# A change to a kernel

A Trainium2 kernel in raw Bass. Each change is traced through the code before it is run; then its result is given, and at the end why.

## The inputs

From the reference program:

~~~python
D_MODEL = 1024
BATCH = 1
SEQ = 128
DEPTH = 2
DEC_BATCH = 1
DEC_SEQ = 256
PAST_LEN = 128
GRID_W = 64
N_MIXERS = 2
N_MLSTM_LAYERS = (DEPTH + 1) // 2
N_ATTN_LAYERS = DEPTH // 2
EPS = 1e-6
M_HEADS = 4
M_DQK = D_MODEL // (2 * M_HEADS)
M_DV = D_MODEL // M_HEADS
M_CHUNK = 128
M_CONV_W = 3
M_QK_DIM = 2 * M_HEADS * M_DQK
M_V_DIM = M_HEADS * M_DV
M_IN_DIM = M_QK_DIM + M_V_DIM + M_V_DIM + 4 * M_HEADS
M_F_BIAS_LO = 3.0
M_F_BIAS_HI = 6.0
A_HEADS = 16
A_KV_HEADS = 4
A_HEAD_DIM = D_MODEL // A_HEADS
A_ROPE_AXIS = A_HEAD_DIM // 2
ROPE_THETA = 10000.0
Q_BLOCK = 128
A_QKV_DIM = (A_HEADS + 2 * A_KV_HEADS) * A_HEAD_DIM
P_HEADS = 8
P_NKEYS = 128
P_NEXPERTS = P_NKEYS * P_NKEYS
P_DKEY = 256
P_TOPK = 16
P_TOKEN_BLOCK = 128
kernel_name = 'hybrid_mlstm_gqa_peer_diffusion_step'
~~~

The reference program's inputs, by name, type and shape:

~~~text
x_prompt: float32 [1, 128, 1024]
x_sample: float32 [1, 256, 1024]
state_mlstm_C: float32 [1, 1, 2, 4, 128, 256]
state_mlstm_n: float32 [1, 1, 2, 4, 128]
state_mlstm_m: float32 [1, 1, 2, 4]
cache_attn_k: float32 [1, 1, 4, 128, 64]
cache_attn_v: float32 [1, 1, 4, 128, 64]
c: float32 [1, 1024]
c_ctx: float32 [1024]
ada_w: float32 [2, 1024, 6144]
ada_b: float32 [2, 6144]
norm_g: float32 [2, 2, 1024]
final_g: float32 [1024]
mlstm_w_in: float32 [1, 1024, 3088]
mlstm_conv_w: float32 [1, 3, 1024]
mlstm_conv_b: float32 [1, 1024]
mlstm_gate_b: float32 [1, 16]
mlstm_head_g: float32 [1, 1024]
mlstm_w_out: float32 [1, 1024, 1024]
attn_w_qkv: float32 [1, 1024, 1536]
attn_q_g: float32 [1, 64]
attn_k_g: float32 [1, 64]
attn_w_out: float32 [1, 1024, 1024]
peer_w_q: float32 [2, 1024, 2048]
peer_subkeys: float32 [2, 8, 2, 128, 128]
peer_u: float32 [2, 16384, 1024]
peer_v: float32 [2, 16384, 1024]
~~~

## The kernel

This version passes the check below. Parts that the changes do not touch are left out, as marked.

~~~python
import concourse.bass as bass
from concourse import mybir
from contextlib import ExitStack
import numpy as np
F32 = mybir.dt.float32
U32 = mybir.dt.uint32
ALU = mybir.AluOpType
ACT = mybir.ActivationFunctionType
AX = mybir.AxisListType
P = 128
D = 1024
KC = D // P
EPS = 1e-6
DEPTH = 2
MH, DQK, DV = 4, 128, 256
KSCALE = DQK ** -0.5
AH, AKV, HD = 16, 4, 64
ASCALE = HD ** -0.5
QKV = (AH + 2 * AKV) * HD
PH, NKEYS, TOPK = 8, 128, 16
NSETS = 2 * PH
EXPERTS = NKEYS * NKEYS
SLOTS = PH * TOPK
GS = 4
GROUPS = SLOTS // GS
RING = 3
WC = 256
WRING = 3
BANKS = 6
NEG = -1.0e30
BLOCKS = {"P": [0], "S": [1, 2]}
COND = [0, 1, 1]
# ... lines 33 to 39 left out
NSMALL = _at
def plan():
    def mlstm(g):
        nb = len(BLOCKS[g])
        yield from (("NORM", 0, 0, b) for b in BLOCKS[g])
        yield from (("MLQK", g, h) for h in range(2))
        yield from (("MLV", g, h) for h in range(2))
        yield ("MLG", g)
        for d in range(2):
            order = list(range(nb))[::1 - 2 * d]
            for n, b in enumerate(order):
                yield ("MLA", g, d, b)
                yield ("MLB", g, d, b)
                if g == "P" or n < nb - 1:
                    yield ("MLC", g, d, b)
        yield ("MLN", g)
        yield from (("MLO", g, h) for h in range(2))
        yield ("T2", 0, g)
        yield from (("OUT", 0, g, h) for h in range(2))
    def attention(g):
        nb = len(BLOCKS[g])
        yield from (("NORM", 1, 0, b) for b in BLOCKS[g])
        yield from (("AQKV", g, h) for h in range(3))
        if g == "S":
            yield ("AC", g)
        yield from (("AN", g, b) for b in range(nb))
        yield from (("AT", g, b) for b in range(nb))
        yield from (("AS", g, b, kv) for b in range(nb) for kv in range(AKV))
        yield ("T2", 1, g)
        yield from (("OUT", 1, g, h) for h in range(2))
    def prep(l, g):
        yield from (("NORM", l, 1, b) for b in BLOCKS[g])
        yield from (("PQ", l, g, q) for q in range(4))
        for b in range(len(BLOCKS[g])):
            yield ("PS", l, g, b)
            yield from (("PT", l, g, b, q) for q in range(4))
            yield from (("PC", l, g, b, q) for q in range(2))
            yield ("PG", l, g, b)
    def spread(l, b, steps):
        steps = list(steps)
        done = 0
        for n, s in enumerate(steps):
            upto = (GROUPS - 2) * n // len(steps)
            if upto > done:
                yield ("GROUPS", l, b, done, upto)
                done = upto
            yield s
        yield ("GROUPS", l, b, done, GROUPS)
        yield ("FIN", l, b)
    yield ("MOD", 0, 0)
    yield ("INIT",)
    yield from (("MOD", 0, q) for q in range(1, 3))
    yield from mlstm("P")
    yield from prep(0, "P")
    yield from spread(0, 0, [*mlstm("S"), *prep(0, "S")])
    yield from spread(0, 1, [*(("MOD", 1, q) for q in range(3)), *attention("P"), *prep(1, "P")])
    yield from spread(0, 2, [])
    yield from spread(1, 0, [*attention("S"), *prep(1, "S")])
    yield ("YOUT", 0)
    yield from spread(1, 1, [])
    yield ("YOUT", 1)
    yield from spread(1, 2, [])
    yield ("YOUT", 2)
PLAN = list(plan())
PLAN[0], PLAN[1] = PLAN[1], PLAN[0]
def psum_tiles(s):
    k = s[0]
    nb = len(BLOCKS[s[1]]) if len(s) > 1 and s[1] in ("P", "S") else 0
    if k == "MOD":
        return "D" * 8
    if k == "NORM":
        return "AD"
    if k == "MLQK":
        return "AAAA"
    if k in ("MLV", "MLO", "AQKV"):
        return "A" * (2 * nb)
    if k == "MLG":
        return "DD"
    if k == "MLA":
        return "DDA"
    if k == "MLB":
        return "AD" * MH if s[1] == "S" else "D" * MH
    if k == "MLC":
        return "D" * (1 + MH)
    if k == "T2":
        return "A" * (2 * len(BLOCKS[s[2]]) + 2)
    if k == "OUT":
        return "D" * (2 * len(BLOCKS[s[2]]))
    if k == "PQ":
        return "AAAA"
    if k == "PS":
        return "DDDDAA"
    if k == "AC":
        return "A"
    if k == "AT":
        return "AAA"
    if k == "AS":
        return "AAAADDDDD"
    if k in ("FIN", "YOUT"):
        return "AA"
    return ""
def weight_tiles(s, A):
    k = s[0]
    def cols(w, first, n, per):
        w = w.rearrange("(k p) n -> p k n", p=P)
        return [(w[:, :, (first + j) * WC:(first + j + 1) * WC], per * (j + 1) - 1) for j in range(n)]
    if k == "MOD":
        w = A["ada_w"][s[1]].rearrange("(p k) n -> p k n", p=P)
        return [(w[:, :, (8 * s[2] + j) * WC:(8 * s[2] + j + 1) * WC], j) for j in range(8)]
    if k == "MLQK":
        return cols(A["mlstm_w_in"][0], 2 * s[2], 2, 2)
    if k == "MLV":
        return cols(A["mlstm_w_in"][0], 4 + 2 * s[2], 2, len(BLOCKS[s[1]]))
    if k == "MLO":
        return cols(A["mlstm_w_in"][0], 8 + 2 * s[2], 2, len(BLOCKS[s[1]]))
    if k == "AQKV":
        return cols(A["attn_w_qkv"][0], 2 * s[2], 2, len(BLOCKS[s[1]]))
    if k == "OUT":
        w = A["mlstm_w_out"] if s[1] == 0 else A["attn_w_out"]
        return cols(w[0], 2 * s[3], 2, len(BLOCKS[s[2]]))
    if k == "PQ":
        return cols(A["peer_w_q"][s[1]], 2 * s[3], 2, 2)
    if k == "PS":
        return [(A["subkeys"][s[1]].rearrange("p (k n) -> p k n", k=KC), 3)]
    return []
ACT_ENDS = ("INIT", "MLQK")
def dve_ends(s):
    return s[0] in ("MLV", "MLG", "MLB", "MLN", "MLO", "OUT", "PT", "PC", "PG", "AN", "FIN", "YOUT") \
        or (s[0] == "MOD" and s[2] != 1)
def trunk(nc, A, O):
    ctx = ExitStack()
    with ctx:
        def sb(name, shape, dt=F32):
            return ctx.enter_context(nc.sbuf_tensor(name, shape, dt))
        def sem(name):
            return ctx.enter_context(nc.semaphore(name))
# ... lines 176 to 183 left out
        gate = sb("gate", [P, 3, SLOTS])
        act_in = sb("act_in", [P, RING, GS])
        act_out = sb("act_out", [P, RING, GS])
        wv = sb("wv", [P, RING, GS])
        cs = sb("cs", [P, KC, 2])
        modT = sb("modT", [P, DEPTH, 48, 2])
        gain = sb("gain", [P, DEPTH, 2, KC, 2])
        st = sb("st", [P, 256])
        ARENA = 8448
        arena = sb("arena", [P, ARENA])
        def cst(name):
            a, n = SMALL[name]
            return small[:, a:a + n]
        ident, ones = cst("ident"), cst("ones")
# ... lines 198 to 200 left out
        ada_b = cst("ada_b").rearrange("p (l n) -> p l n", l=DEPTH)
        conv_w = cst("conv_w").rearrange("p (f j) -> p f j", j=3)
        w_gate = cst("w_gate").rearrange("p (k n) -> p k n", k=KC)
        def area(at, *shape):
            n = 1
            for v in shape:
                n *= v
            assert at + n <= ARENA, (at, shape)
            a = arena[:, at:at + n]
            if len(shape) == 2:
                a = a.rearrange("p (a b) -> p a b", b=shape[1])
            if len(shape) == 3:
                a = a.rearrange("p (a b c) -> p a b c", b=shape[1], c=shape[2])
            return a, at + n
        xn, at = area(0, D)
# ... lines 216 to 221 left out
        W = xn[:, 0:512].rearrange("p (h n) -> p h n", n=P)
        WT = xn[:, 512:1024].rearrange("p (h n) -> p h n", n=P)
# ... lines 224 to 235 left out
        sc, at = area(at, NSETS, NKEYS)
        cand, at = area(at, PH // 2, TOPK * TOPK)
        top1 = Nflat[:, 0:256].rearrange("p (s k) -> p s k", k=TOPK)
        i1f = Nflat[:, 256:512].rearrange("p (s k) -> p s k", k=TOPK)
        topc = Nflat[:, 512:640].rearrange("p (s k) -> p s k", k=TOPK)
        pij = Nflat[:, 640:896].rearrange("p (a s) -> p a s", a=2)
        i1u = xn[:, 0:256].bitcast(U32).rearrange("p (s k) -> p s k", k=TOPK)
        posu = xn[:, 256:384].bitcast(U32).rearrange("p (s k) -> p s k", k=TOPK)
        piju = xn[:, 384:640].bitcast(U32).rearrange("p (a s) -> p a s", a=2)
        e12 = xn[:, 640:896].rearrange("p (a s) -> p a s", a=2)
        def cols(a, n):
            return st[:, a:a + n]
# ... lines 248 to 257 left out
        mpp = cols(220, 4)
        smx, nsmx, rsum, rrs = cols(224, 4), cols(228, 4), cols(232, 4), cols(236, 4)
        gsum, grec = cols(240, 8), cols(248, 8)
        gtmp = sb("gtmp", [P, 4, 32])
        gates_all = gtmp[:, 0].rearrange("p (b n) -> p b n", b=2)
        acc = ctx.enter_context(nc.psum_tensor("acc", [P, D], F32))
        banks = [ctx.enter_context(nc.psum_tensor(f"bank{i}", [P, 512], F32)) for i in range(BANKS)]
# ... lines 265 to 267 left out
        tile_full = sem("tile_full")
        freed = {"A": sem("act_emptied_tile"), "D": sem("dve_emptied_tile")}
        act_step, dve_step = sem("act_step"), sem("dve_step")
# ... lines 271 to 277 left out
        dots, gelus, weighted, diags, summed = sem("dots"), sem("gelus"), sem("weighted"), sem("diags"), sem("summed")
        sum_read, y_done, stored = sem("sum_read"), sem("y_done"), sem("stored")
        def places(eng, chain):
            owner, seen = [], {}
            count = {"A": 0, "D": 0}
            place = {"first": 0, "acts": 0, "dves": 0, "step": None, "chain": 0}
            def begin(s, with_tensor=True):
                if place["step"] is not None:
                    place["acts"] += place["step"][0] in ACT_ENDS
                    place["dves"] += dve_ends(place["step"])
                place["first"] = len(owner)
                before = dict(count)
                for e in psum_tiles(s):
                    count[e] += 1
                    owner.append((e, count[e]))
                place["step"] = s
                if with_tensor and place["first"]:
                    eng.wait_ge(tile_full, place["first"])
                if before["A"]:
                    eng.wait_ge(freed["A"], before["A"])
                if place["acts"]:
                    eng.wait_ge(act_step, place["acts"])
                if before["D"]:
                    eng.wait_ge(freed["D"], before["D"])
                if place["dves"]:
                    eng.wait_ge(dve_step, place["dves"])
            def open_tile(j):
                n = place["first"] + j
                if n >= BANKS:
                    e, c = owner[n - BANKS]
                    eng.wait_ge(freed[e], c)
                return banks[n % BANKS]
            def full_tile(j):
                n = place["first"] + j
                eng.wait_ge(tile_full, n + 1)
                return banks[n % BANKS]
            def emptied(j):
                e, c = owner[place["first"] + j]
                eng.wait_ge(freed[e], c)
            def next_of(sem, k=1):
                key = id(sem)
                seen[key] = seen.get(key, 0) + k
                eng.wait_ge(sem, seen[key])
            def note(ins):
                ins.then_inc(chain, 1)
                place["chain"] += 1
            def settle():
                if place["chain"]:
                    eng.wait_ge(chain, place["chain"])
            def link(ins):
                note(ins)
                settle()
            return begin, open_tile, full_tile, emptied, next_of, note, settle, link
        def tok(b):
            return slice(b * P, (b + 1) * P)
        GORDER = [(0, 0), (0, 1), (0, 2), (1, 0), (1, 1), (1, 2)]
        def run_groups(eng, s, body):
            _, l, b, lo, hi = s
            base = GORDER.index((l, b)) * GROUPS
            g = lo
            if g == 0:
                body(base, 0, base % RING, True, (base // RING))
                g = 1
            whole = (hi - g) // RING
            if whole >= 2:
                with eng.Fori(0, whole) as i:
                    for k in range(RING):
                        n = base + g + k
                        body(i * RING + n, i * (RING * GS) + (g + k) * GS, n % RING, False, i + n // RING)
                g += whole * RING
            for k in range(g, hi):
                n = base + k
                body(n, k * GS, n % RING, False, n // RING)
        block = ctx.enter_context(nc.Block())
        @block.sync
        def _(sp):
            sp.dma_start(small[:], A["small"]).then_inc(inputs_in, 16)
            sp.dma_start(x[:, 0, :], A["x_prompt"][0]).then_inc(inputs_in, 16)
            sp.dma_start(x[:, 1:3, :], A["x_sample"][0].rearrange("(b p) n -> p b n", p=P)).then_inc(inputs_in, 16)
            tiles, free_at, n = 0, [], 0
            for s in PLAN:
                for src, last in weight_tiles(s, A):
                    if n >= WRING:
                        sp.wait_ge(tile_full, free_at[n - WRING])
                    sp.dma_start(wt[:, n % WRING, :].rearrange("p (k n) -> p k n", k=KC), src)\
                        .then_inc(w_in[n % WRING], 16)
                    free_at.append(tiles + last + 1)
                    n += 1
                tiles += len(psum_tiles(s))
        @block.gpsimd
        def _(pool):
            for n, (l, b) in enumerate(GORDER):
                pool.wait_ge(experts_chosen, n + 1)
                for g in range(n * GROUPS, (n + 1) * GROUPS):
                    if g >= RING:
                        pool.wait_ge(summed, g - RING + 1)
                    for j in range(GS):
                        r = (g % RING) * GS + j
                        slot = (g - n * GROUPS) * GS + j
                        nc.gpsimd.indirect_dma_start(
                            out=rows[:, r, :], out_offset=None, in_=A["uv"],
                            in_offset=bass.IndirectOffsetOnAxis(ap=eidx[:, b, slot:slot + 1], axis=0))\
                            .then_inc(rows_in[r], 16)
        @block.tensor
        def _(pe):
            begin, open_tile, full_tile, emptied, next_of, note, settle, link = places(pe, None)
            used = [0]
            def mm(out, lhsT, rhs, start, stop):
                return nc.tensor.matmul(out, lhsT, rhs, start=start, stop=stop)
            def weights():
                n = used[0]
                used[0] += 1
                pe.wait_ge(w_in[n % WRING], 16 * (n // WRING + 1))
                return wt[:, n % WRING, :].rearrange("p (k n) -> p k n", k=KC)
            def product(out, lhs, rhs):
                for k in range(KC):
                    last = mm(out, lhs(k), rhs(k), k == 0, k == KC - 1)
                return last
            def transposes(out, ins):
                for i, a in enumerate(ins):
                    last = nc.tensor.transpose(out[:, i * P:(i + 1) * P], a, ident)
                return last
            def by_token(n_tiles, blocks):
                for j in range(n_tiles):
                    w = weights()
                    for b in range(blocks):
                        t = open_tile(j * blocks + b)
                        product(t[:, 0:WC], lambda k: hT[:, k, tok(b)], lambda k: w[:, k, :]).then_inc(tile_full, 1)
            def by_feature(n_tokens):
                for j in range(2):
                    w = weights()
                    for i in range(2):
                        t = open_tile(2 * j + i)
                        product(t[:, 0:n_tokens], lambda k: w[:, k, i * P:(i + 1) * P],
                                lambda k: hT[:, k, 0:n_tokens]).then_inc(tile_full, 1)
            def on_all_partitions(j, column):
                for i in range(2):
                    t = open_tile(j + i)
                    for k in range(4):
                        last = mm(t[:, k * P:(k + 1) * P], column(4 * i + k).to_broadcast([P, P]), ident, True, True)
                    last.then_inc(tile_full, 1)
            def group(n, slot, ring, first, turn):
                if first and isinstance(n, int) and n:
                    pe.wait_ge(sum_read, n // GROUPS)
                pe.wait_ge(diags, n + 1)
                for j in range(GS):
                    r = ring * GS + j
                    for h in range(2):
                        last = nc.tensor.matmul(acc[:, h * 512:(h + 1) * 512], diag[:, r, :],
                                                rows[:, r, D + h * 512:D + (h + 1) * 512],
                                                start=first and j == 0, stop=True, skip_group_check=True)
                last.then_inc(summed, 1)
            pe.wait_ge(inputs_in, 48)
            for s in PLAN:
                k = s[0]
                if k == "GROUPS":
                    run_groups(pe, s, group)
                    continue
                begin(s, False)
                if k == "MOD":
                    for j in range(8):
                        w = weights()
                        t = open_tile(j)
                        for i in range(2):
                            last = product(t[:, 2 * i:2 * i + 2], lambda q: w[:, q, i * P:(i + 1) * P], lambda q: cs[:, q, :])
                        last.then_inc(tile_full, 1)
                elif k == "NORM":
                    next_of(normed)
                    for i in range(2):
                        transposes(open_tile(i), [xn[:, (4 * i + q) * P:(4 * i + q + 1) * P] for q in range(4)])\
                            .then_inc(tile_full, 1)
                elif k == "MLQK":
                    by_feature(P * len(BLOCKS[s[1]]))
# ... lines 451 to 540 left out
                    def values(i):
                        emptied(4 + i)
                        for c in range(nk):
                            v = vc[:, kv, :] if nk == 3 and c == 0 else \
                                qkv[:, c - (nk == 3), (AH + AKV + kv) * HD:(AH + AKV + kv + 1) * HD]
                            last = mm(out[:, i * HD:(i + 1) * HD], pTa[i % 2][:, c * P:(c + 1) * P], v,
                                      c == 0, c == nk - 1)
                        return last
# ... lines 549 to 562 left out
        def _(act):
            begin, open_tile, full_tile, emptied, next_of, note, settle, link = places(act, act_chain)
            sent = {"stored": 0, "state_out": 0}
            def f(out, in_, func, **kw):
                return nc.scalar.activation(out, in_, func, **kw)
            def copy_tile(j, out, n=512, view=None):
                t = full_tile(j)[:, 0:n]
                f(out, view(t) if view else t, ACT.Copy).then_inc(freed["A"], 1)
            def rsqrt_parts(src, n=D):
                f(xn, src, ACT.Square, accum_out=ssq[:, 0:1]).then_inc(squares, 1)
                next_of(mean_sq)
                f(sd[:, 0:1], ms[:, 0:1], ACT.Sqrt).then_inc(root, 1)
            def group(n, slot, ring, first, turn):
                act.wait_ge(dots, n + 1)
                f(act_out[:, ring, :], act_in[:, ring, :], ACT.Gelu).then_inc(gelus, 1)
                act.wait_ge(weighted, n + 1)
                for j in range(GS):
                    last = f(diag[:, ring * GS + j, :], ident, ACT.Copy, scale=wv[:, ring, j:j + 1])
                last.then_inc(diags, 1)
            def store(out, in_):
                act.dma_start(out, in_).then_inc(stored, 16)
                sent["stored"] += 1
            act.wait_ge(inputs_in, 48)
            for s in PLAN:
                k = s[0]
                if k == "GROUPS":
                    run_groups(act, s, group)
                    continue
                begin(s)
                settle()
                if k == "INIT":
                    f(cs[:].rearrange("p k c -> p (k c)"), cst("cond"), ACT.Silu).then_inc(act_step, 1)
                elif k == "NORM":
                    _, l, w, b = s
                    c = COND[b]
                    rsqrt_parts(x[:, b, :])
                    t = full_tile(0)
                    place = tok(b - (b > 0))
                    for q in range(4):
                        last = f(hT[:, q, place], t[:, q * P:(q + 1) * P], ACT.Identity,
                                 scale=gain[:, l, w, q, c:c + 1], bias=modT[:, l, 24 * w + q, c:c + 1])
                    last.then_inc(freed["A"], 1)
                elif k == "MLQK":
                    _, g, half = s
# ... lines 607 to 716 left out
                    copy_tile(2, kTa[:, :, tok(b + (g == "S"))], 512, lambda t: t.rearrange("p (v n) -> p v n", n=P))
# ... lines 718 to 737 left out
        def _(dve):
            begin, open_tile, full_tile, emptied, next_of, note, settle, link = places(dve, dve_chain)
            V = nc.vector
            def bc(ap, n):
                return ap.unsqueeze(len(ap.shape)).to_broadcast([*ap.shape, n])
            def rsqrt(n, width):
                V.tensor_scalar(ms[:, 0:n], ssq[:, 0:n], 1.0 / width, EPS, ALU.mult, ALU.add).then_inc(mean_sq, 1)
                next_of(root)
                link(V.reciprocal(rstd[:, 0:n], sd[:, 0:n]))
            def top16(vals, idx, src):
                link(V.max(vals[:, 0:8], src))
                link(V.max_index(idx[:, 0:8], vals[:, 0:8], src))
                link(V.match_replace(src, vals[:, 0:8], src, NEG))
                link(V.max(vals[:, 8:16], src))
                return V.max_index(idx[:, 8:16], vals[:, 8:16], src)
            def group(b):
                def body(n, slot, ring, first, turn):
                    for j in range(GS):
                        r = ring * GS + j
                        dve.wait_ge(rows_in[r], turn * 16 + 16)
                        last = V.tensor_tensor_reduce(out=rows[:, r, 0:D], in0=rows[:, r, 0:D], in1=xb[:, b, :],
                                                      scale=1.0, scalar=0.0, op0=ALU.mult, op1=ALU.add,
                                                      accum_out=act_in[:, ring, j:j + 1])
                    last.then_inc(dots, 1)
                    dve.wait_ge(gelus, n + 1)
                    g = gate[:, b, slot:slot + GS] if isinstance(slot, int) else gate[:, b, bass.ds(slot, GS)]
                    V.tensor_tensor(wv[:, ring, :], act_out[:, ring, :], g, ALU.mult).then_inc(weighted, 1)
                return body
            dve.wait_ge(inputs_in, 48)
            for s in PLAN:
                k = s[0]
                if k == "GROUPS":
                    if s[3] == 0:
                        dve.wait_ge(experts_chosen, GORDER.index((s[1], s[2])) + 1)
                    run_groups(dve, s, group(s[2]))
                    continue
                begin(s)
                settle()
                if k == "MOD":
                    _, l, q = s
                    for j in range(8):
                        t = full_tile(j)
                        n = slice(16 * q + 2 * j, 16 * q + 2 * j + 2)
                        V.tensor_tensor(modT[:, l, n, :], t[:, 0:4].rearrange("p (n c) -> p n c", c=2),
                                              bc(ada_b[:, l, n], 2), ALU.add).then_inc(freed["D"], 1)
                    emptied(7)
                    if q != 1:
                        w = q // 2
                        at_ = 8 if q == 0 else 32
                        link(V.tensor_scalar(gain[:, l, w], modT[:, l, at_:at_ + 8, :], 1.0, None, ALU.add))
                        V.tensor_tensor(gain[:, l, w], gain[:, l, w], bc(norm_g[:, l, w], 2), ALU.mult).then_inc(dve_step, 1)
                elif k == "NORM":
                    _, l, w, b = s
                    c = COND[b]
                    next_of(squares)
                    rsqrt(1, D)
                    V.tensor_scalar(xn, x[:, b, :], rstd[:, 0:1], None, ALU.mult).then_inc(normed, 1)
                    t = full_tile(1)
                    place = tok(b - (b > 0))
# ... lines 797 to 842 left out
                    V.tensor_copy(bt[:, 0:nb, :], t[:, 0:16 * nb].rearrange("p (b n) -> p b n", n=16)).then_inc(freed["D"], 1)
# ... lines 844 to 855 left out
                    V.tensor_tensor(W, t, each(mask[:, d, :]), ALU.add).then_inc(freed["D"], 1)
# ... lines 857 to 866 left out
                    V.scalar_tensor_tensor(Wf, t[:], KSCALE, Wf, ALU.mult, ALU.mult).then_inc(freed["D"], 1)
# ... lines 868 to 873 left out
                            V.tensor_tensor(Nn[:, h, :], t[:, 0:DV + 1], Nn[:, h, :], ALU.add).then_inc(freed["D"], 1)
# ... lines 875 to 877 left out
                            V.tensor_copy(Nn[:, h, :], t[:, 0:DV + 1]).then_inc(freed["D"], 1)
# ... lines 879 to 899 left out
                    V.tensor_tensor(W, t[:].rearrange("p (h n) -> p h n", n=P), bc(dw[:, 4:8], P), ALU.mult).then_inc(freed["D"], 1)
# ... lines 901 to 932 left out
                elif k == "OUT":
# ... lines 934 to 937 left out
                    for j in range(2):
                        for b in range(nb):
# ... lines 940 to 943 left out
                            V.tensor_tensor(tmp, t[:, 0:WC], gbc[:, c], ALU.mult).then_inc(freed["D"], 1)
# ... lines 945 to 947 left out
                            if i < 2 * nb - 1:
                                note(last)
                    last.then_inc(dve_step, 1)
                elif k == "PS":
                    for i in range(4):
                        t = full_tile(i)
                        V.tensor_copy(sc[:, 4 * i:4 * i + 4, :], t[:].rearrange("p (e n) -> p e n", n=NKEYS)).then_inc(freed["D"], 1)
                elif k == "PT":
                    q = s[4]
                    for e in range(4 * q, 4 * q + 4):
                        last = top16(top1[:, e, :], i1u[:, e, :], sc[:, e, :])
                        if e < 4 * q + 3:
                            note(last)
                    last.then_inc(dve_step, 1)
                elif k == "PC":
                    q = s[4]
                    h0 = 4 * q
                    t2 = top1.rearrange("p (h a) k -> p h a k", a=2)[:, h0:h0 + 4]
                    c4 = cand.rearrange("p h (i j) -> p h i j", j=TOPK)
                    link(V.tensor_tensor(c4, bc(t2[:, :, 0, :], TOPK),
                                           t2[:, :, 1, :].unsqueeze(2).to_broadcast([P, 4, TOPK, TOPK]), ALU.add))
                    for h in range(4):
                        last = top16(topc[:, h0 + h, :], posu[:, h0 + h, :], cand[:, h, :])
                        if h < 3:
                            note(last)
                    last.then_inc(dve_step, 1)
                elif k == "PG":
                    _, l, g, b = s
                    blk = BLOCKS[g][b]
                    pos = posu.rearrange("p h k -> p (h k)")
                    link(V.tensor_copy(gsum, topc[:, :, 0]))
                    V.tensor_tensor(topc, topc, bc(gsum, TOPK), ALU.subtract).then_inc(tops, 1)
                    note(V.tensor_scalar(piju[:, 0, :], pos, 4, None, ALU.logical_shift_right))
                    note(V.tensor_scalar(piju[:, 1, :], pos, 15, None, ALU.bitwise_and))
# ... lines 982 to 1052 left out
                        V.tensor_copy(pTa[i % 2][:, 0:n], t[:, 0:n]).then_inc(freed["D"], 1)
# ... lines 1054 to 1056 left out
                    V.tensor_tensor(o, t[:, 0:4 * HD].rearrange("p (h n) -> p h n", n=HD), bc(rrs, HD), ALU.mult).then_inc(freed["D"], 1)
# ... lines 1058 to 1073 left out
_OUTS = [("y_prompt", (1, 128, 1024)), ("y_sample", (1, 256, 1024)), ("new_C", (1, 1, 2, 4, 128, 256)),
# ... lines 1075 to 1078 left out
    def by_feature(a):
        return np.ascontiguousarray(a).reshape(-1, P).T
    def everywhere(a):
        return np.broadcast_to(np.ascontiguousarray(a).reshape(1, -1), (P, a.size))
# ... lines 1083 to 1087 left out
    upto, since = s[:, None] <= s[None, :], s[:, None] >= s[None, :]
# ... lines 1089 to 1102 left out
def kernel(**inputs):
# ... lines 1104 to 1113 left out
    A = {n: nc.dram_tensor(f"in_{n}", a.shape, mybir.dt.from_np(a.dtype), kind="ExternalInput").ap() for n, a in arrays.items()}
    O = {n: nc.dram_tensor(f"out_{n}", shape, F32, kind="ExternalOutput").ap() for n, shape in _OUTS}
# ... lines 1116 to 1119 left out
~~~

## The check

Each version is built for the chip and then run in the instruction-level simulator with its race detector on. The run must end, and the outputs must be finite and agree with the reference within bounds. A version can fail by a data race, a semaphore race, a deadlock, NaN or inf, wrong values, a read of memory that it has not written, or a refusal by the build. The simulator fills memory that was never written with NaN and refuses most reads of bytes that still belong to an earlier tile.

## Change 1, to the kernel above

~~~diff
--- before.py
+++ after.py
@@ -21,9 +21,9 @@
 NSETS = 2 * PH
 EXPERTS = NKEYS * NKEYS
 SLOTS = PH * TOPK
-GS = 4
+GS = 2
 GROUPS = SLOTS // GS
-RING = 3
+RING = 6
 WC = 256
 WRING = 3
 BANKS = 6
@@ -67,46 +67,53 @@
         yield from (("AS", g, b, kv) for b in range(nb) for kv in range(AKV))
         yield ("T2", 1, g)
         yield from (("OUT", 1, g, h) for h in range(2))
-    def prep(l, g):
+    def queries(l, g):
         yield from (("NORM", l, 1, b) for b in BLOCKS[g])
         yield from (("PQ", l, g, q) for q in range(4))
-        for b in range(len(BLOCKS[g])):
-            yield ("PS", l, g, b)
-            yield from (("PT", l, g, b, q) for q in range(4))
-            yield from (("PC", l, g, b, q) for q in range(2))
-            yield ("PG", l, g, b)
+    def choice(l, g, b):
+        yield ("PS", l, g, b)
+        yield from (("PT", l, g, b, q) for q in range(4))
+        yield from (("PC", l, g, b, q) for q in range(2))
+        yield ("PG", l, g, b)
     def spread(l, b, steps):
         steps = list(steps)
         done = 0
         for n, s in enumerate(steps):
-            upto = (GROUPS - 2) * n // len(steps)
+            upto = (GROUPS - 4) * n // len(steps)
             if upto > done:
                 yield ("GROUPS", l, b, done, upto)
                 done = upto
             yield s
         yield ("GROUPS", l, b, done, GROUPS)
         yield ("FIN", l, b)
-    yield ("MOD", 0, 0)
     yield ("INIT",)
-    yield from (("MOD", 0, q) for q in range(1, 3))
-    yield from mlstm("P")
-    yield from prep(0, "P")
-    yield from spread(0, 0, [*mlstm("S"), *prep(0, "S")])
-    yield from spread(0, 1, [*(("MOD", 1, q) for q in range(3)), *attention("P"), *prep(1, "P")])
-    yield from spread(0, 2, [])
-    yield from spread(1, 0, [*attention("S"), *prep(1, "S")])
-    yield ("YOUT", 0)
-    yield from spread(1, 1, [])
-    yield ("YOUT", 1)
-    yield from spread(1, 2, [])
+    yield from (("MOD", 0, q) for q in range(2))
+    context = list(mlstm("P"))
+    for s in context:
+        if s == ("MLB", "P", 0, 0):
+            yield ("MOD", 0, 2)
+        if s == ("MLC", "P", 0, 0):
+            yield ("MOD", 0, 3)
+        if s == ("MLB", "P", 1, 0):
+            yield ("MOD", 0, 4)
+        if s == ("MLC", "P", 1, 0):
+            yield ("MOD", 0, 5)
+        yield s
+    yield from queries(0, "P")
+    yield from choice(0, "P", 0)
+    yield from spread(0, 0, [*mlstm("S"), *queries(0, "S"), *choice(0, "S", 0)])
+    yield from spread(0, 1, [*choice(0, "S", 1), *(("MOD", 1, q) for q in range(6))])
+    yield from spread(0, 2, [*attention("P"), *queries(1, "P"), *choice(1, "P", 0)])
+    yield from spread(1, 0, [*attention("S"), *queries(1, "S"), *choice(1, "S", 0)])
+    yield from spread(1, 1, [*choice(1, "S", 1), ("YOUT", 0)])
+    yield from spread(1, 2, [("YOUT", 1)])
     yield ("YOUT", 2)
 PLAN = list(plan())
-PLAN[0], PLAN[1] = PLAN[1], PLAN[0]
 def psum_tiles(s):
     k = s[0]
     nb = len(BLOCKS[s[1]]) if len(s) > 1 and s[1] in ("P", "S") else 0
     if k == "MOD":
-        return "D" * 8
+        return "AADADADD"
     if k == "NORM":
         return "AD"
     if k == "MLQK":
@@ -138,6 +145,7 @@
     if k in ("FIN", "YOUT"):
         return "AA"
     return ""
+MOD_ROWS, MOD_COLUMNS = (0, 1, 3, 5), (2, 4, 6, 7)
 def weight_tiles(s, A):
     k = s[0]
     def cols(w, first, n, per):
@@ -145,7 +153,7 @@
         return [(w[:, :, (first + j) * WC:(first + j + 1) * WC], per * (j + 1) - 1) for j in range(n)]
     if k == "MOD":
         w = A["ada_w"][s[1]].rearrange("(p k) n -> p k n", p=P)
-        return [(w[:, :, (8 * s[2] + j) * WC:(8 * s[2] + j + 1) * WC], j) for j in range(8)]
+        return [(w[:, :, (4 * s[2] + j) * WC:(4 * s[2] + j + 1) * WC], MOD_ROWS[j]) for j in range(4)]
     if k == "MLQK":
         return cols(A["mlstm_w_in"][0], 2 * s[2], 2, 2)
     if k == "MLV":
@@ -163,9 +171,27 @@
         return [(A["subkeys"][s[1]].rearrange("p (k n) -> p k n", k=KC), 3)]
     return []
 ACT_ENDS = ("INIT", "MLQK")
+IDLE = {"P": ("INIT", "MLN", "PT", "PC", "PG", "AN"), "A": ("PT", "PC", "OUT"), "D": ("INIT", "PQ", "AQKV", "T2", "AC")}
 def dve_ends(s):
     return s[0] in ("MLV", "MLG", "MLB", "MLN", "MLO", "OUT", "PT", "PC", "PG", "AN", "FIN", "YOUT") \
-        or (s[0] == "MOD" and s[2] != 1)
+        or (s[0] == "MOD" and s[2] in (1, 4))
+def needed(i, who):
+    s = PLAN[i]
+    def after(*kinds):
+        return max(j for j in range(i) if PLAN[j][0] in kinds) + 1
+    if s[0] in ("MLQK", "MLV", "MLG", "PQ", "AQKV"):
+        return after("NORM")
+    if s[0] == "MOD":
+        return after("INIT")
+    if s[0] == "MLO" and who == "P":
+        return after("NORM")
+    if s[0] == "OUT" and who == "P":
+        return after("T2")
+    if s[0] == "PS" and who != "D":
+        return after("PQ")
+    if s[0] == "AS" and who == "P":
+        return after("AT")
+    return i
 def trunk(nc, A, O):
     ctx = ExitStack()
     with ctx:
@@ -188,6 +214,7 @@
         cs = sb("cs", [P, KC, 2])
         modT = sb("modT", [P, DEPTH, 48, 2])
         gain = sb("gain", [P, DEPTH, 2, KC, 2])
+        mod_rows = sb("mod_rows", [2, 2, WC])
         st = sb("st", [P, 256])
         ARENA = 8448
         arena = sb("arena", [P, ARENA])
@@ -258,7 +285,7 @@
         mpp = cols(220, 4)
         smx, nsmx, rsum, rrs = cols(224, 4), cols(228, 4), cols(232, 4), cols(236, 4)
         gsum, grec = cols(240, 8), cols(248, 8)
-        gtmp = sb("gtmp", [P, 4, 32])
+        gtmp = xn[:, 0:128].rearrange("p (a n) -> p a n", a=4)
         gates_all = gtmp[:, 0].rearrange("p (b n) -> p b n", b=2)
         acc = ctx.enter_context(nc.psum_tensor("acc", [P, D], F32))
         banks = [ctx.enter_context(nc.psum_tensor(f"bank{i}", [P, 512], F32)) for i in range(BANKS)]
@@ -280,27 +307,32 @@
         def places(eng, chain):
             owner, seen = [], {}
             count = {"A": 0, "D": 0}
-            place = {"first": 0, "acts": 0, "dves": 0, "step": None, "chain": 0}
-            def begin(s, with_tensor=True):
-                if place["step"] is not None:
-                    place["acts"] += place["step"][0] in ACT_ENDS
-                    place["dves"] += dve_ends(place["step"])
+            place = {"first": 0, "acts": 0, "dves": 0, "chain": 0}
+            before = []
+            def begin(i, who):
+                s = PLAN[i]
                 place["first"] = len(owner)
-                before = dict(count)
+                before.append((len(owner), place["acts"], place["dves"], count["A"], count["D"]))
+                if s[0] == "GROUPS":
+                    return
                 for e in psum_tiles(s):
                     count[e] += 1
                     owner.append((e, count[e]))
-                place["step"] = s
-                if with_tensor and place["first"]:
-                    eng.wait_ge(tile_full, place["first"])
-                if before["A"]:
-                    eng.wait_ge(freed["A"], before["A"])
-                if place["acts"]:
-                    eng.wait_ge(act_step, place["acts"])
-                if before["D"]:
-                    eng.wait_ge(freed["D"], before["D"])
-                if place["dves"]:
-                    eng.wait_ge(dve_step, place["dves"])
+                place["acts"] += s[0] in ACT_ENDS
+                place["dves"] += dve_ends(s)
+                if s[0] in IDLE[who]:
+                    return
+                tiles, acts, dves, by_act, by_dve = before[needed(i, who)]
+                if who != "P" and tiles:
+                    eng.wait_ge(tile_full, tiles)
+                if by_act:
+                    eng.wait_ge(freed["A"], by_act)
+                if acts:
+                    eng.wait_ge(act_step, acts)
+                if by_dve:
+                    eng.wait_ge(freed["D"], by_dve)
+                if dves:
+                    eng.wait_ge(dve_step, dves)
             def open_tile(j):
                 n = place["first"] + j
                 if n >= BANKS:
@@ -331,23 +363,27 @@
         def tok(b):
             return slice(b * P, (b + 1) * P)
         GORDER = [(0, 0), (0, 1), (0, 2), (1, 0), (1, 1), (1, 2)]
-        def run_groups(eng, s, body):
+        def run_groups(eng, s, body, last_ones):
             _, l, b, lo, hi = s
             base = GORDER.index((l, b)) * GROUPS
+            def straight(g0, g1):
+                for g in range(g0, g1):
+                    n = base + g
+                    body(n, g * GS, n % RING, n // RING, g)
             g = lo
-            if g == 0:
-                body(base, 0, base % RING, True, (base // RING))
-                g = 1
+            if g < 3:
+                straight(g, min(3, hi))
+                g = min(3, hi)
             whole = (hi - g) // RING
             if whole >= 2:
                 with eng.Fori(0, whole) as i:
                     for k in range(RING):
                         n = base + g + k
-                        body(i * RING + n, i * (RING * GS) + (g + k) * GS, n % RING, False, i + n // RING)
+                        body(i * RING + n, i * (RING * GS) + (g + k) * GS, n % RING, i + n // RING, None)
                 g += whole * RING
-            for k in range(g, hi):
-                n = base + k
-                body(n, k * GS, n % RING, False, n // RING)
+            straight(g, hi)
+            if hi == GROUPS:
+                last_ones(base + GROUPS)
         block = ctx.enter_context(nc.Block())
         @block.sync
         def _(sp):
@@ -416,9 +452,7 @@
                     for k in range(4):
                         last = mm(t[:, k * P:(k + 1) * P], column(4 * i + k).to_broadcast([P, P]), ident, True, True)
                     last.then_inc(tile_full, 1)
-            def group(n, slot, ring, first, turn):
-                if first and isinstance(n, int) and n:
-                    pe.wait_ge(sum_read, n // GROUPS)
+            def add_up(n, ring, first):
                 pe.wait_ge(diags, n + 1)
                 for j in range(GS):
                     r = ring * GS + j
@@ -427,20 +461,34 @@
                                                 rows[:, r, D + h * 512:D + (h + 1) * 512],
                                                 start=first and j == 0, stop=True, skip_group_check=True)
                 last.then_inc(summed, 1)
+            def group(n, slot, ring, turn, g):
+                if g == 2 and n >= GROUPS:
+                    pe.wait_ge(sum_read, n // GROUPS)
+                if g is None or g >= 2:
+                    add_up(n - 2, (ring - 2) % RING, g == 2)
+            def last_groups(n):
+                add_up(n - 2, (n - 2) % RING, False)
+                add_up(n - 1, (n - 1) % RING, False)
             pe.wait_ge(inputs_in, 48)
-            for s in PLAN:
+            for n_entry, s in enumerate(PLAN):
                 k = s[0]
+                begin(n_entry, "P")
                 if k == "GROUPS":
-                    run_groups(pe, s, group)
+                    run_groups(pe, s, group, last_groups)
                     continue
-                begin(s, False)
                 if k == "MOD":
-                    for j in range(8):
-                        w = weights()
-                        t = open_tile(j)
-                        for i in range(2):
-                            last = product(t[:, 2 * i:2 * i + 2], lambda q: w[:, q, i * P:(i + 1) * P], lambda q: cs[:, q, :])
-                        last.then_inc(tile_full, 1)
+                    for j in range(5):
+                        if j < 4:
+                            w = weights()
+                            t = open_tile(MOD_ROWS[j])
+                            product(t[0:2, 0:WC], lambda q: cs[:, q, :], lambda q: w[:, q, :]).then_inc(tile_full, 1)
+                        if j:
+                            t = open_tile(MOD_COLUMNS[j - 1])
+                            emptied(MOD_ROWS[j - 1])
+                            for i in range(2):
+                                last = nc.tensor.transpose(t[:, 2 * i:2 * i + 2],
+                                                           mod_rows[0:2, (j - 1) % 2, i * P:(i + 1) * P], ident[0:2, 0:2])
+                            last.then_inc(tile_full, 1)
                 elif k == "NORM":
                     next_of(normed)
                     for i in range(2):
@@ -572,26 +620,35 @@
                 f(xn, src, ACT.Square, accum_out=ssq[:, 0:1]).then_inc(squares, 1)
                 next_of(mean_sq)
                 f(sd[:, 0:1], ms[:, 0:1], ACT.Sqrt).then_inc(root, 1)
-            def group(n, slot, ring, first, turn):
-                act.wait_ge(dots, n + 1)
-                f(act_out[:, ring, :], act_in[:, ring, :], ACT.Gelu).then_inc(gelus, 1)
+            def diagonals(n, ring):
                 act.wait_ge(weighted, n + 1)
                 for j in range(GS):
                     last = f(diag[:, ring * GS + j, :], ident, ACT.Copy, scale=wv[:, ring, j:j + 1])
                 last.then_inc(diags, 1)
+            def group(n, slot, ring, turn, g):
+                act.wait_ge(dots, n + 1)
+                f(act_out[:, ring, :], act_in[:, ring, :], ACT.Gelu).then_inc(gelus, 1)
+                if g != 0:
+                    diagonals(n - 1, (ring - 1) % RING)
+            def last_groups(n):
+                diagonals(n - 1, (n - 1) % RING)
             def store(out, in_):
                 act.dma_start(out, in_).then_inc(stored, 16)
                 sent["stored"] += 1
             act.wait_ge(inputs_in, 48)
-            for s in PLAN:
+            for n_entry, s in enumerate(PLAN):
                 k = s[0]
+                begin(n_entry, "A")
                 if k == "GROUPS":
-                    run_groups(act, s, group)
+                    run_groups(act, s, group, last_groups)
                     continue
-                begin(s)
                 settle()
                 if k == "INIT":
                     f(cs[:].rearrange("p k c -> p (k c)"), cst("cond"), ACT.Silu).then_inc(act_step, 1)
+                elif k == "MOD":
+                    for j in range(4):
+                        t = full_tile(MOD_ROWS[j])
+                        f(mod_rows[0:2, j % 2, :], t[0:2, 0:WC], ACT.Copy).then_inc(freed["A"], 1)
                 elif k == "NORM":
                     _, l, w, b = s
                     c = COND[b]
@@ -744,14 +801,31 @@
                 V.tensor_scalar(ms[:, 0:n], ssq[:, 0:n], 1.0 / width, EPS, ALU.mult, ALU.add).then_inc(mean_sq, 1)
                 next_of(root)
                 link(V.reciprocal(rstd[:, 0:n], sd[:, 0:n]))
-            def top16(vals, idx, src):
-                link(V.max(vals[:, 0:8], src))
-                link(V.max_index(idx[:, 0:8], vals[:, 0:8], src))
-                link(V.match_replace(src, vals[:, 0:8], src, NEG))
-                link(V.max(vals[:, 8:16], src))
-                return V.max_index(idx[:, 8:16], vals[:, 8:16], src)
+            def top16(vals, idx, srcs):
+                sets = range(len(srcs))
+                for e in sets:
+                    note(V.max(vals[:, e, 0:8], srcs[e]))
+                settle()
+                for e in sets:
+                    note(V.max_index(idx[:, e, 0:8], vals[:, e, 0:8], srcs[e]))
+                settle()
+                for e in sets:
+                    note(V.match_replace(srcs[e], vals[:, e, 0:8], srcs[e], NEG))
+                settle()
+                for e in sets:
+                    note(V.max(vals[:, e, 8:16], srcs[e]))
+                settle()
+                for e in sets:
+                    last = V.max_index(idx[:, e, 8:16], vals[:, e, 8:16], srcs[e])
+                    if e < len(srcs) - 1:
+                        note(last)
+                last.then_inc(dve_step, 1)
+            def weigh(b, n, slot, ring):
+                dve.wait_ge(gelus, n + 1)
+                g = gate[:, b, slot:slot + GS] if isinstance(slot, int) else gate[:, b, bass.ds(slot, GS)]
+                V.tensor_tensor(wv[:, ring, :], act_out[:, ring, :], g, ALU.mult).then_inc(weighted, 1)
             def group(b):
-                def body(n, slot, ring, first, turn):
+                def body(n, slot, ring, turn, g):
                     for j in range(GS):
                         r = ring * GS + j
                         dve.wait_ge(rows_in[r], turn * 16 + 16)
@@ -759,32 +833,32 @@
                                                       scale=1.0, scalar=0.0, op0=ALU.mult, op1=ALU.add,
                                                       accum_out=act_in[:, ring, j:j + 1])
                     last.then_inc(dots, 1)
-                    dve.wait_ge(gelus, n + 1)
-                    g = gate[:, b, slot:slot + GS] if isinstance(slot, int) else gate[:, b, bass.ds(slot, GS)]
-                    V.tensor_tensor(wv[:, ring, :], act_out[:, ring, :], g, ALU.mult).then_inc(weighted, 1)
+                    if g != 0:
+                        weigh(b, n - 1, slot - GS, (ring - 1) % RING)
                 return body
+            def last_groups(b):
+                return lambda n: weigh(b, n - 1, SLOTS - GS, (n - 1) % RING)
             dve.wait_ge(inputs_in, 48)
-            for s in PLAN:
+            for n_entry, s in enumerate(PLAN):
                 k = s[0]
+                begin(n_entry, "D")
                 if k == "GROUPS":
                     if s[3] == 0:
                         dve.wait_ge(experts_chosen, GORDER.index((s[1], s[2])) + 1)
-                    run_groups(dve, s, group(s[2]))
+                    run_groups(dve, s, group(s[2]), last_groups(s[2]))
                     continue
-                begin(s)
                 settle()
                 if k == "MOD":
                     _, l, q = s
-                    for j in range(8):
-                        t = full_tile(j)
-                        n = slice(16 * q + 2 * j, 16 * q + 2 * j + 2)
+                    for j in range(4):
+                        t = full_tile(MOD_COLUMNS[j])
+                        n = slice(8 * q + 2 * j, 8 * q + 2 * j + 2)
                         V.tensor_tensor(modT[:, l, n, :], t[:, 0:4].rearrange("p (n c) -> p n c", c=2),
-                                              bc(ada_b[:, l, n], 2), ALU.add).then_inc(freed["D"], 1)
-                    emptied(7)
-                    if q != 1:
-                        w = q // 2
-                        at_ = 8 if q == 0 else 32
-                        link(V.tensor_scalar(gain[:, l, w], modT[:, l, at_:at_ + 8, :], 1.0, None, ALU.add))
+                                        bc(ada_b[:, l, n], 2), ALU.add).then_inc(freed["D"], 1)
+                    emptied(MOD_COLUMNS[3])
+                    if q in (1, 4):
+                        w = q // 4
+                        link(V.tensor_scalar(gain[:, l, w], modT[:, l, 8 * q:8 * q + 8, :], 1.0, None, ALU.add))
                         V.tensor_tensor(gain[:, l, w], gain[:, l, w], bc(norm_g[:, l, w], 2), ALU.mult).then_inc(dve_step, 1)
                 elif k == "NORM":
                     _, l, w, b = s
@@ -954,11 +1028,8 @@
                         V.tensor_copy(sc[:, 4 * i:4 * i + 4, :], t[:].rearrange("p (e n) -> p e n", n=NKEYS)).then_inc(freed["D"], 1)
                 elif k == "PT":
                     q = s[4]
-                    for e in range(4 * q, 4 * q + 4):
-                        last = top16(top1[:, e, :], i1u[:, e, :], sc[:, e, :])
-                        if e < 4 * q + 3:
-                            note(last)
-                    last.then_inc(dve_step, 1)
+                    n = slice(4 * q, 4 * q + 4)
+                    top16(top1[:, n, :], i1u[:, n, :], [sc[:, e, :] for e in range(4 * q, 4 * q + 4)])
                 elif k == "PC":
                     q = s[4]
                     h0 = 4 * q
@@ -966,11 +1037,8 @@
                     c4 = cand.rearrange("p h (i j) -> p h i j", j=TOPK)
                     link(V.tensor_tensor(c4, bc(t2[:, :, 0, :], TOPK),
                                            t2[:, :, 1, :].unsqueeze(2).to_broadcast([P, 4, TOPK, TOPK]), ALU.add))
-                    for h in range(4):
-                        last = top16(topc[:, h0 + h, :], posu[:, h0 + h, :], cand[:, h, :])
-                        if h < 3:
-                            note(last)
-                    last.then_inc(dve_step, 1)
+                    n = slice(h0, h0 + 4)
+                    top16(topc[:, n, :], posu[:, n, :], [cand[:, h, :] for h in range(4)])
                 elif k == "PG":
                     _, l, g, b = s
                     blk = BLOCKS[g][b]
~~~

### Trace

1. The hunks in the diff's order.
 - `GS` 4 to 2 and `RING` 3 to 6: row slots, `act_in`, `act_out`, `wv`, `diag`.
 - `plan()`: `prep` becomes `queries` and `choice`; MOD has six quarters per layer, four inside `mlstm("P")`; blocks overlap differently.
 - MOD tiles become "AADADADD", with `MOD_ROWS` and `MOD_COLUMNS`; four weight tiles each.
 - `IDLE` and `needed`: fewer waits in `begin`.
 - New `mod_rows` in SBUF; `gtmp` becomes a view of `xn[:, 0:128]`.
 - `run_groups`: three straight groups, a loop, then `last_ones`; PE lags two groups, ACT and DVE one.
 - PE, ACT and DVE MOD bodies.
 - `top16` batched over four sets; callers adapted.

2. Slot counts. `RING * GS` stays 12, and GROUPS becomes 64. Pool uses `r = (g % RING) * GS + j`, and DVE uses `ring * GS + j` with `turn * 16 + 16`. Group 64: ring 4, slots 8 and 9, turn 10. Its wait is 176; those slots were loaded by groups 4, 10, ..., 64, which is 11 loads. The counts match.

3. The loop arithmetic. With lo=0 and hi=1, `straight(0, 1)` runs; a next lo=1 resumes at 1 and unrolls through 2. From g=3 the loop adds six to n per trip, so the ring is constant and `turn` is `i + n // RING`. `slot - GS` is at least 4 there. Only unrolled calls compare `n >= GROUPS`. `None != 0` is true, so looped groups do the lagged work. Nothing is skipped.

4. Does the lag lose a group? PE adds 0..61 in bodies 2..63, then 62 and 63 in `last_groups`. `first` is true at g==2, which adds group 0, after `sum_read >= n // GROUPS`. ACT makes diagonals 0..62 in bodies 1..63 and 63 at the end. DVE weighs likewise, the last with `SLOTS - GS` = 126. Each group is handled once, and `start` comes on the first.

5. Can the lag deadlock with six slots? Pool loads g once `summed >= g - 5`, so group g-6 has been added. PE adds g-6 in body g-4, using a diagonal made in ACT body g-5 from a weight made in DVE body g-5. All precede body g. A chunk ending at hi leaves at most two groups unsummed, within six slots, and the steps between need neither. At the end, `weigh` of 63 waits for `gelus` from body 63, already issued by ACT. No cycle appears.

6. Ring reuse. DVE overwrites `act_in` for n+6 only after `rows_in`, whose load waited for `summed >= n + 1`. That sum waited for `diags`, hence `weighted`, `gelus` and `dots`. The same chain covers `act_out`, `wv`, `diag` and `rows`.

7. MOD on PE opens tiles 0; 1, 2; 3, 4; 5, 6; 7, in bank order. The tile letters give A at 0, 1, 3, 5 and D at 2, 4, 6, 7, so `emptied(MOD_ROWS[j - 1])` waits for the ACT copy before each transpose. Is `mod_rows` overwritten early? ACT at j=2 writes slot 0 after `full_tile(3)`, `tile_full >= first + 4`; the transposes filling tile 2 came earlier on PE, and the Trainium skill's TensorE page states that matmuls complete in program order. At j=3 tile 5 covers tile 4. The next MOD's first copy waits beyond tile 7. Closed.

8. Shapes. `t[0:2, 0:WC]` comes from a [128,2] stationary and a [128,256] moving operand: 256 fp32 columns, half a bank. A transpose of [2,128] with `ident[0:2, 0:2]` gives [128,2]. All are fp32 in SBUF and PSUM, legal for PE. The product accumulates in its own bank tile, so a later transpose's flag clears no open sum. Weight column `(4q + j) * WC` gives features 8q+2j and 8q+2j+1. Gain quarters 1 and 4 are features 8..15 and 32..39, the old ranges.

9. Are modulations ready? NORM with w=0 needs quarters 0 and 1, before `mlstm("P")`. Quarters 2 to 5 come at P's MLB and MLC entries, both emitted since `g == "P"`. OUT, NORM w=1 and FIN come later, and T2, NORM and FIN take full waits. Layer 1's six MODs precede `attention("P")`. `free_at` uses the row tiles, which are the last readers of the weights.

10. The relaxed waits. `before[needed(i, who)]` always has an entry, as it is appended first. MOD gets `act_step >= 1` from INIT, so `cs` is written. PQ waits through NORM, covering `hT`. PS on PE waits through PQ's four ACT copies. OUT on PE waits through T2. AS on PE waits through the last AT; `emptied(4 + i)` stands for `pTa`. Skipped entries still count tiles and steps, and the next nonidle full wait collects them.

11. Does ACT's early PS disturb running groups? Within `spread(0, 1)` the choice is for block 2 while groups read `xb[:, 1, :]`, if PS fills `xb` per block. The bodies are left out. Layer 1's choices follow the FIN of the same block in layer 0.

12. `gtmp` on `xn`. MLG waits through NORM, including `tile_full`, so the transposes of `xn` are done before the overwrite. W, which overlaps it, is written in MLA after a full wait, including `dve_step` of MLG. Whether anything reads `gtmp` after MLG, or MLQK scratch lies there, is in left-out lines. FIN(0, 0) now runs between `queries(0, "S")` and `choice(0, "S", 1)`; whether its scratch covers the queries is left out too.

13. `top16`. Each phase notes four instructions and settles before the next, so `match_replace` follows every first `max_index`. The last `max_index` increments `dve_step`, counted once per PT or PC; the other three are on the chain, settled at the next entry. PC q=1 rewrites `cand` after that `dve_step` wait.

14. Space. `mod_rows` adds 2048 bytes per partition and dropping `gtmp` returns 512. The total cannot be formed from the printed buffers.

15. Weighing. No printed line yields a failure. The riskiest new access is the `mod_rows` reuse, closed by `full_tile(MOD_ROWS[j])`; the ring lag closes by Pool's `summed` wait. The remaining risk sits in left-out scratch aliases under the relaxed waits, with a race or wrong values as the likeliest forms. The forecast is a pass.

Verdict before the run: it passes the check (chance of passing: 70 in 100).

### Result

The version passed the check.

## Why change 1 passed

A near version was refused by the build:

~~~text
AssertionError: ran out of SBUF while allocating tensor gtmp (dt.float32[128, 4, 32]); need 512B, have 176B (base=229168, top=229344)
  line 1184, in kernel: trunk(nc, A, O)
  line 288, in trunk: gtmp = sb("gtmp", [P, 4, 32])
  line 199, in sb: return ctx.enter_context(nc.sbuf_tensor(name, shape, dt))
~~~

From that version to this one:

~~~diff
--- before.py
+++ after.py
@@ -286,5 +286,5 @@
         smx, nsmx, rsum, rrs = cols(224, 4), cols(228, 4), cols(232, 4), cols(236, 4)
         gsum, grec = cols(240, 8), cols(248, 8)
-        gtmp = sb("gtmp", [P, 4, 32])
+        gtmp = xn[:, 0:128].rearrange("p (a n) -> p a n", a=4)
         gates_all = gtmp[:, 0].rearrange("p (b n) -> p b n", b=2)
         acc = ctx.enter_context(nc.psum_tensor("acc", [P, D], F32))
~~~

The easiest break is space. `mod_rows = sb("mod_rows", [2, 2, WC])` takes 2 * 256 * 4 = 2048 bytes on every partition. `GS * RING` stays 12, so the printed ring buffers do not grow.

The near version kept `gtmp = sb("gtmp", [P, 4, 32])`. Its 4 * 32 * 4 = 512 bytes met "have 176B" (229344 - 229168), 336 short. Without `mod_rows`, 176 + 2048 = 2224 bytes would have been free there, so the old kernel had room.

This version makes `gtmp` a view of `xn[:, 0:128]`, which allocates nothing. The deciding rule, that each allocation must fit below `top`, comes from the message. The SBUF page gives 224 KiB active (229376 bytes) but about 208 KiB usable after descriptor scratch; the message's limit of 229344 does not show that 16 KiB deduction.

The view must also be safe in time. In `begin`, MLG waits through the last NORM, including `tile_full`, so PE has finished transposing `xn`. `W`, on the same bytes, is written in MLA after a full wait that includes MLG's `dve_step`. No printed line reads or writes `gtmp` or `gates_all` beyond their definitions, so their use in MLG is inferred from the name and the users are in left-out lines; the simulator run found no conflict.

On a chip. No chip run of this version is shown, and a pass in the simulator leaves that open.

The trace in hindsight. The forecast was right. Step 12 carries the aliasing argument, and steps 5 to 7 correctly close the ring and `mod_rows` reuse. Step 14 counts 2048 added and 512 returned but ties them to no limit; the message now supplies it: 176 bytes free.

Step 9 is false in "T2, NORM and FIN take full waits": `IDLE["D"]` contains "T2", so DVE returns there without waiting. DVE's OUT takes the full wait instead, so the conclusion stands. Step 13 is inexact in "settled at the next entry": on DVE a GROUPS entry reaches `continue` before `settle()`, so the three are settled at the next entry that is not GROUPS, which does not change the outcome.

Steps 11 and 12 left block scratch and later `gtmp` readers to unseen lines; the run showed no fault from them in the simulator.

To carry over. When a change adds an SBUF tensor to a nearly full kernel, count its bytes on every partition. If another tensor becomes a view to pay for it, check the waits before its first write and before the next write of the shared bytes.
